# Contiguous column layout for the pre-mix norm, modulation and in-projection; split load of the key weights; shared expert finished before the first routed pass; new opening of the gather and scatter pipeline

A Trainium2 kernel in raw Bass, reviewed for correctness before it was run.

## The reference

~~~python
import math
import jax, jax.numpy as jnp
from jax import lax
import numpy as np
D_MODEL = 1024
BATCH = 1
SEQ = 512
DEPTH = 1
GRID_W = 64
CTX_LEN = 256
ATTN_HEADS = 4
ATTN_QK_DIM = 64
ATTN_V_DIM = 2 * ATTN_QK_DIM
ATTN_WIDTH = ATTN_HEADS * ATTN_V_DIM
QKV_WIDTH = 3 * ATTN_WIDTH
AXIS_DIM = ATTN_QK_DIM // 2
ROPE_THETA = 10000.0
Q_BLOCK = 128
POOL_WIDTH = D_MODEL - ATTN_WIDTH
POOL_WINDOWS = (2, 4, 8, 16)
N_POOL_GROUPS = len(POOL_WINDOWS)
POOL_GROUP = POOL_WIDTH // N_POOL_GROUPS
IN_WIDTH = QKV_WIDTH + POOL_WIDTH
N_EXPERTS = 64
TOP_K = 8
N_GROUPS = 8
TOPK_GROUPS = 4
EXPERT_DIM = 256
SHARED_DIM = 256
ROUTED_SCALE = 2.5
EXPERT_BLOCK = 256
EPS = 1e-6
kernel_name = "hybrid_diffattn_pool_moe_dit_layer"
def rmsnorm(x, g):
    xf = x.astype(jnp.float32)
    y = xf * lax.rsqrt(jnp.mean(xf * xf, axis=-1, keepdims=True) + EPS)
    return (y * g.astype(jnp.float32)).astype(x.dtype)
def adaln(cvec, w, b):
    m = jax.nn.silu(cvec) @ w + b
    return jnp.split(m, 6, axis=-1)
def modulate(h, shift, scale):
    return h * (1.0 + scale) + shift
def axial_rope_tables(rows):
    row = jnp.broadcast_to(jnp.arange(rows)[:, None], (rows, GRID_W)).reshape(-1).astype(jnp.float32)
    col = jnp.broadcast_to(jnp.arange(GRID_W)[None, :], (rows, GRID_W)).reshape(-1).astype(jnp.float32)
    freqs = ROPE_THETA ** (-jnp.arange(0, AXIS_DIM, 2, dtype=jnp.float32) / AXIS_DIM)
    ar = row[:, None] * freqs
    ac = col[:, None] * freqs
    return (jnp.cos(ar), jnp.sin(ar), jnp.cos(ac), jnp.sin(ac))
def rope_axis(x, cos, sin):
    x1, x2 = jnp.split(x, 2, axis=-1)
    cos = cos[None, :, None, :]
    sin = sin[None, :, None, :]
    return jnp.concatenate([x1 * cos - x2 * sin, x2 * cos + x1 * sin], axis=-1)
def rope2d(x, tabs):
    cr, sr, cc, sc = tabs
    out = jnp.concatenate([rope_axis(x[..., :AXIS_DIM], cr, sr), rope_axis(x[..., AXIS_DIM:], cc, sc)], axis=-1)
    return out.astype(x.dtype)
def split_q(pq):
    b, n, _ = pq.shape
    q = pq.reshape(b, n, ATTN_HEADS, 2, ATTN_QK_DIM)
    return q[..., 0, :], q[..., 1, :]
def split_kv(pkv):
    b, n, _ = pkv.shape
    k = pkv[..., :ATTN_WIDTH].reshape(b, n, ATTN_HEADS, 2, ATTN_QK_DIM)
    v = pkv[..., ATTN_WIDTH:].reshape(b, n, ATTN_HEADS, ATTN_V_DIM)
    return k[..., 0, :], k[..., 1, :], v
def bhnd(x):
    return jnp.swapaxes(x, 1, 2)
def diff_lambda(lq1, lk1, lq2, lk2, lam_init):
    f = jnp.float32
    return (jnp.exp(jnp.sum(lq1.astype(f) * lk1.astype(f))) - jnp.exp(jnp.sum(lq2.astype(f) * lk2.astype(f)))
            + lam_init)
def diff_attn(q1, q2, k1, k2, v, lam):
    scale = ATTN_QK_DIM ** -0.5
    s1 = jnp.einsum('bhqd,bhkd->bhqk', q1, k1, preferred_element_type=jnp.float32) * scale
    s2 = jnp.einsum('bhqd,bhkd->bhqk', q2, k2, preferred_element_type=jnp.float32) * scale
    a = jax.nn.softmax(s1, axis=-1) - lam * jax.nn.softmax(s2, axis=-1)
    return jnp.einsum('bhqk,bhkd->bhqd', a.astype(v.dtype), v)
def blocked_diff_attn(q1, q2, k1, k2, v, lam):
    b, h, n, d = q1.shape
    nb = n // Q_BLOCK
    to_blocks = lambda q: jnp.moveaxis(q.reshape(b, h, nb, Q_BLOCK, d), 2, 0)
    o = lax.map(lambda qq: diff_attn(qq[0], qq[1], k1, k2, v, lam), (to_blocks(q1), to_blocks(q2)))
    return jnp.moveaxis(o, 0, 2).reshape(b, h, n, ATTN_V_DIM)
def attn_heads_out(o, g_subln, lam_init):
    o = rmsnorm(o, g_subln) * (1.0 - lam_init)
    b, h, n, dv = o.shape
    return bhnd(o).reshape(b, n, h * dv)
def pool_mix(p, w_pool, b_pool, pool_scale):
    b, n, _ = p.shape
    pf = p.astype(jnp.float32)
    cs = jnp.concatenate([jnp.zeros((b, 1, POOL_WIDTH), jnp.float32), jnp.cumsum(pf, axis=1)], axis=1)
    t = jnp.arange(n)
    outs = []
    for gi, w in enumerate(POOL_WINDOWS):
        lo = jnp.clip(t - w // 2, 0, n)
        hi = jnp.clip(t + (w - w // 2), 0, n)
        sl = slice(gi * POOL_GROUP, (gi + 1) * POOL_GROUP)
        csg = cs[..., sl]
        mean = (csg[:, hi] - csg[:, lo]) / (hi - lo).astype(jnp.float32)[None, :, None]
        outs.append(mean - pf[..., sl])
    d = jnp.stack(outs, axis=2)
    y = jnp.einsum('bngc,gce->bnge', d, w_pool.astype(jnp.float32)).reshape(b, n, POOL_WIDTH) + b_pool
    return (y * pool_scale).astype(p.dtype)
def swiglu(t, wg, wu, wd):
    return (jax.nn.silu(t @ wg) * (t @ wu)) @ wd
def moe_ffn(h, w_router, router_bias, w_e_gate, w_e_up, w_e_down, w_sh_gate, w_sh_up, w_sh_down):
    b, n, d = h.shape
    t = h.reshape(-1, d)
    T = t.shape[0]
    scores = jax.nn.sigmoid((t @ w_router).astype(jnp.float32))
    biased = scores + router_bias.astype(jnp.float32)
    grp = biased.reshape(T, N_GROUPS, N_EXPERTS // N_GROUPS)
    grp_score = lax.top_k(grp, 2)[0].sum(-1)
    _, top_groups = lax.top_k(grp_score, TOPK_GROUPS)
    group_mask = jax.nn.one_hot(top_groups, N_GROUPS, dtype=jnp.float32).sum(1) > 0
    expert_mask = jnp.repeat(group_mask, N_EXPERTS // N_GROUPS, axis=1)
    _, top_e = lax.top_k(jnp.where(expert_mask, biased, -jnp.inf), TOP_K)
    wts = jnp.take_along_axis(scores, top_e, axis=1)
    wts = wts / jnp.sum(wts, axis=-1, keepdims=True) * ROUTED_SCALE
    A = T * TOP_K
    flat_e = top_e.reshape(-1)
    flat_tok = jnp.repeat(jnp.arange(T, dtype=jnp.int32), TOP_K)
    flat_w = wts.reshape(-1)
    order = jnp.argsort(flat_e)
    sorted_e = flat_e[order]
    counts = jnp.bincount(flat_e, length=N_EXPERTS)
    starts = jnp.cumsum(counts) - counts
    padded = ((counts + EXPERT_BLOCK - 1) // EXPERT_BLOCK) * EXPERT_BLOCK
    pends = jnp.cumsum(padded)
    pstarts = pends - padded
    dest = pstarts[sorted_e] + (jnp.arange(A) - starts[sorted_e])
    P = A + N_EXPERTS * EXPERT_BLOCK
    nblk = P // EXPERT_BLOCK
    slot_tok = jnp.full((P,), T, jnp.int32).at[dest].set(flat_tok[order])
    slot_w = jnp.zeros((P,), jnp.float32).at[dest].set(flat_w[order])
    block_e = jnp.minimum(jnp.searchsorted(pends, jnp.arange(nblk) * EXPERT_BLOCK, side='right'), N_EXPERTS - 1)
    t_pad = jnp.concatenate([t, jnp.zeros((1, d), t.dtype)], axis=0)
    def expert_block(args):
        tok, wb, e = args
        xb = t_pad[tok]
        yb = swiglu(xb, w_e_gate[e], w_e_up[e], w_e_down[e])
        return yb * wb[:, None]
    yb = lax.map(expert_block, (slot_tok.reshape(nblk, EXPERT_BLOCK), slot_w.reshape(nblk, EXPERT_BLOCK), block_e))
    routed = jax.ops.segment_sum(yb.reshape(P, d), slot_tok, num_segments=T + 1)[:T]
    shared = swiglu(t, w_sh_gate, w_sh_up, w_sh_down)
    return (routed + shared).astype(h.dtype).reshape(b, n, d)
def setup_inputs(seed: int = 0) -> dict:
    key = jax.random.key(seed)
    ks = jax.random.split(key, 32)
    f32 = jnp.float32
    L, D, E, F, FS = DEPTH, D_MODEL, N_EXPERTS, EXPERT_DIM, SHARED_DIM
    def nrm(k, shape, scale=1.0):
        return jax.random.normal(k, shape, f32) * scale
    def gain(k, shape, s=0.05):
        return 1.0 + s * jax.random.normal(k, shape, f32)
    return {
        "x": nrm(ks[0], (BATCH, SEQ, D)),
        "c": nrm(ks[1], (BATCH, D)),
        "ctx": nrm(ks[2], (BATCH, CTX_LEN, D)),
        "c_ctx": nrm(ks[3], (D,)),
        "w_ada": nrm(ks[4], (L, D, 6 * D), D ** -0.5),
        "b_ada": nrm(ks[5], (L, 6 * D), 0.01),
        "g_pre_mix": gain(ks[6], (L, D)),
        "g_post_mix": gain(ks[7], (L, D)),
        "g_pre_ffn": gain(ks[8], (L, D)),
        "g_post_ffn": gain(ks[9], (L, D)),
        "w_in": nrm(ks[10], (L, D, IN_WIDTH), D ** -0.5),
        "lambda_q1": nrm(ks[11], (L, ATTN_QK_DIM), 0.1),
        "lambda_k1": nrm(ks[12], (L, ATTN_QK_DIM), 0.1),
        "lambda_q2": nrm(ks[13], (L, ATTN_QK_DIM), 0.1),
        "lambda_k2": nrm(ks[14], (L, ATTN_QK_DIM), 0.1),
        "g_subln": gain(ks[15], (L, ATTN_V_DIM)),
        "w_pool": nrm(ks[16], (L, N_POOL_GROUPS, POOL_GROUP, POOL_GROUP), POOL_GROUP ** -0.5),
        "b_pool": nrm(ks[17], (L, POOL_WIDTH), 0.01),
        "pool_scale": gain(ks[18], (L, POOL_WIDTH), 0.1),
        "w_out": nrm(ks[19], (L, D, D), D ** -0.5),
        "w_router": nrm(ks[20], (L, D, E), D ** -0.5),
        "router_bias": nrm(ks[21], (L, E), 0.01),
        "w_e_gate": nrm(ks[22], (L, E, D, F), D ** -0.5),
        "w_e_up": nrm(ks[23], (L, E, D, F), D ** -0.5),
        "w_e_down": nrm(ks[24], (L, E, F, D), F ** -0.5),
        "w_sh_gate": nrm(ks[25], (L, D, FS), D ** -0.5),
        "w_sh_up": nrm(ks[26], (L, D, FS), D ** -0.5),
        "w_sh_down": nrm(ks[27], (L, FS, D), FS ** -0.5),
    }
def reference(x, c, ctx, c_ctx, w_ada, b_ada, g_pre_mix, g_post_mix, g_pre_ffn, g_post_ffn, w_in,
              lambda_q1, lambda_k1, lambda_q2, lambda_k2, g_subln, w_pool, b_pool, pool_scale, w_out,
              w_router, router_bias, w_e_gate, w_e_up, w_e_down, w_sh_gate, w_sh_up, w_sh_down):
    n = x.shape[1]
    rows = n // GRID_W
    tabs = axial_rope_tables(rows)
    ex = lambda m: m[:, None, :]
    for l in range(DEPTH):
        last = l == DEPTH - 1
        lam_init = 0.8 - 0.6 * math.exp(-0.3 * l)
        sh_a, sc_a, g_a, sh_f, sc_f, g_f = adaln(c, w_ada[l], b_ada[l])
        csh_a, csc_a, cg_a, csh_f, csc_f, cg_f = adaln(c_ctx, w_ada[l], b_ada[l])
        lam = diff_lambda(lambda_q1[l], lambda_k1[l], lambda_q2[l], lambda_k2[l], lam_init)
        hx = modulate(rmsnorm(x, g_pre_mix[l]), ex(sh_a), ex(sc_a))
        hc = modulate(rmsnorm(ctx, g_pre_mix[l]), csh_a, csc_a)
        px = hx @ w_in[l]
        q1x, q2x = split_q(px[..., :ATTN_WIDTH])
        k1x, k2x, vx = split_kv(px[..., ATTN_WIDTH:QKV_WIDTH])
        q1x, q2x, k1x, k2x = (rope2d(t, tabs) for t in (q1x, q2x, k1x, k2x))
        k1c, k2c, vc = split_kv(hc @ w_in[l][:, ATTN_WIDTH:QKV_WIDTH])
        k1_all = jnp.concatenate([bhnd(k1c), bhnd(k1x)], axis=2)
        k2_all = jnp.concatenate([bhnd(k2c), bhnd(k2x)], axis=2)
        v_all = jnp.concatenate([bhnd(vc), bhnd(vx)], axis=2)
        att_x = blocked_diff_attn(bhnd(q1x), bhnd(q2x), k1_all, k2_all, v_all, lam)
        att_x = attn_heads_out(att_x, g_subln[l], lam_init)
        pool_x = pool_mix(px[..., QKV_WIDTH:], w_pool[l], b_pool[l], pool_scale[l])
        yx = jnp.concatenate([att_x, pool_x], axis=-1) @ w_out[l]
        x = x + ex(g_a) * rmsnorm(yx, g_post_mix[l])
        if not last:
            q1c, q2c = split_q(hc @ w_in[l][:, :ATTN_WIDTH])
            att_c = diff_attn(bhnd(q1c), bhnd(q2c), bhnd(k1c), bhnd(k2c), bhnd(vc), lam)
            att_c = attn_heads_out(att_c, g_subln[l], lam_init)
            pool_c = pool_mix(hc @ w_in[l][:, QKV_WIDTH:], w_pool[l], b_pool[l], pool_scale[l])
            yc = jnp.concatenate([att_c, pool_c], axis=-1) @ w_out[l]
            ctx = ctx + cg_a * rmsnorm(yc, g_post_mix[l])
        moe_w = (w_router[l], router_bias[l], w_e_gate[l], w_e_up[l], w_e_down[l],
                 w_sh_gate[l], w_sh_up[l], w_sh_down[l])
        hx = modulate(rmsnorm(x, g_pre_ffn[l]), ex(sh_f), ex(sc_f))
        x = x + ex(g_f) * rmsnorm(moe_ffn(hx, *moe_w), g_post_ffn[l])
        if not last:
            hc = modulate(rmsnorm(ctx, g_pre_ffn[l]), csh_f, csc_f)
            ctx = ctx + cg_f * rmsnorm(moe_ffn(hc, *moe_w), g_post_ffn[l])
    return x
_drawn_inputs = setup_inputs
def setup_inputs(seed=0):
    import zlib
    import numpy as np
    out = dict(_drawn_inputs(seed))
    spreads = {}
    factors = {}
    for name, (base, spread) in spreads.items():
        noise = np.random.default_rng([zlib.crc32(name.encode()), seed]).standard_normal(out[name].shape)
        drawn = base * np.exp(spread * noise) if base else spread * noise
        out[name] = __import__('jax').numpy.asarray(drawn.astype(out[name].dtype))
    for name, factor in factors.items():
        out[name] = (out[name] * factor).astype(out[name].dtype)
    return out
~~~

## The kernel before

This version passed the check below.

Parts that the change does not touch are left out, as marked.

~~~python
from contextlib import ExitStack
import concourse.bass as bass
import numpy as np
from concourse import mybir
F32 = mybir.dt.float32
F32R = mybir.dt.float32r
I32 = mybir.dt.int32
U32 = mybir.dt.uint32
ALU = mybir.AluOpType
ACT = mybir.ActivationFunctionType
AX = mybir.AxisListType.X
P = 128
D = 1024
KD = D // P
T = 512
NT = T // P
CTX = 256
NC_ = CTX // P
KEYS = CTX + T
NKEY = KEYS // P
HEADS = 4
E = 64
TOPK = 8
F = 256
FJ = F // P
GRID_W = 64
EPS = 1e-6
LAM_INIT = 0.2
SCALE = 64 ** -0.5
ROUTED_SCALE = 2.5
WINDOWS = (2, 4, 8, 16)
FAR = 8192.0
NE = E + 1
SUB = 64
MAXB = 128
PAIRS = MAXB // 2
FIRST_KS = 3
CW = KD * F
EW = 3 * CW
IOTA = 128
MAGIC = 12582912.0
PAD = 8
TP = T + 2 * PAD
NB = 6
ADDED = 2
C_ID = 0
C_EPS = C_ID + P
FIRST = C_EPS + 1
C_TRI = FIRST
C_ONE = C_TRI + P
C_IOTA = C_ONE + P
C_JLT = C_IOTA + IOTA
C_TOK = C_JLT + 64
C_U = C_TOK + NT
C_HALF = C_U + 1
C_LO = C_HALF + 1
C_FAC = C_LO + P
C_QUART = C_FAC + 64
NCONST = C_QUART + 1
# ... lines 60 to 89 left out
def build(nc, a, hbuf, sums, out):
    with ExitStack() as ctx:
        def sb(name, shape, dt=F32):
            return ctx.enter_context(nc.sbuf_tensor(name, shape, dt))
        def sem(name):
            return ctx.enter_context(nc.semaphore(name))
# ... lines 96 to 110 left out
        with ExitStack() as first:
            def sb1(name, shape, dt=F32):
                return first.enter_context(nc.sbuf_tensor(name, shape, dt))
# ... lines 114 to 118 left out
        with ExitStack() as second:
            def sb2(name, shape, dt=F32):
                return second.enter_context(nc.sbuf_tensor(name, shape, dt))
# ... lines 122 to 124 left out
        with ExitStack() as third:
            def sb3(name, shape, dt=F32):
                return third.enter_context(nc.sbuf_tensor(name, shape, dt))
            acc = sb3("acc", [P, 2, NT, D])
            fscr = sb3("fscr", [P, D])
        psum = ctx.enter_context(nc.psum_tensor("psum", [P, 4096], F32))
# ... lines 131 to 197 left out
        x1b = wring[:, 5 * EW:5 * EW + NT * D].rearrange("p (t n) -> p t n", t=NT)
        sg_sh = rows[:, 2048:2304]
        hmid_sh = rows[:, 2304:2560]
        hT_sh = rows[:, 2560:3072].rearrange("p (b j q) -> p b j q", b=2, j=FJ)
        sg = rows[:, 2048:2304]
        hmid = rows[:, 2304:2560]
        hTb = rows[:, 2560:2816].rearrange("p (j q) -> p j q", j=FJ)
        sc2 = vec[:, 0:16].rearrange("p (k s) -> p k s", s=2)
        c2 = vec[:, 16:32].rearrange("p (s k) -> p s k", s=2)
        gcol = vec[:, 32:40]
        bcol = vec[:, 40:56].rearrange("p (r k) -> p r k", r=2)
        modc = vec[:, 56:88].rearrange("p (r k s) -> p r k s", r=2, s=2)
        ssq = vec[:, 88:94]
        rstd = vec[:, 94:100]
        gsub = vec[:, 100:101]
        bpool = vec[:, 101:105]
        pscale = vec[:, 105:109]
        dots = vec[:, 109:111]
        lam = vec[:, 111:112]
        ossq = vec[:, 120:136]
        orst = vec[:, 136:152]
        yssq = vec[:, 152:156]
        yrst = vec[:, 156:160]
        hssq = vec[:, 160:164]
        hrst = vec[:, 164:168]
        fssq = vec[:, 168:172]
        frst = vec[:, 172:176]
        btab = vec[:, 176:180]
        rsum = vec[:, 180:184]
        srow = vec[:, 184:186]
        s_c = sem("c_loaded")
        s_cst = sem("identity_loaded")
        s_rot = sem("rotation_loaded")
        s_small = sem("small_loaded")
        s_gb = sem("pre_mix_columns_loaded")
        s_x = sem("x_loaded")
        s_ctx = sem("ctx_loaded")
        s_wa = [sem(f"ada_row_loaded{i}") for i in range(KD)]
        s_win = [sem(f"w_in_{n}_loaded") for n in ("k", "q", "pool", "v")]
        s_wrow = [sem(f"ada_half_row_loaded{i}") for i in range(2)]
        s_pz = sem("ada_sums_cleared")
        s_pmul = sem("ada_half_row_times_silu")
        s_brow = sem("b_ada_loaded")
        s_part = [sem(f"ada_half_row_added{i}") for i in range(2)]
        s_ad2 = sem("ada_shift_scale")
        s_ad0 = sem("ada_bank_cleared")
        s_ad2d = sem("ada_shift_scale_kept")
        s_dots = sem("lambda_dots")
# ... lines 246 to 261 left out
        s_adc = sem("ada_columns")
        s_mod = sem("modulated")
        s_ip = sem("in_projection")
        s_ipe = sem("in_projection_evacuated")
        s_rope = sem("rotated")
        s_pd = sem("pool_differences")
# ... lines 268 to 328 left out
        s_sum0 = sem("sums_cleared")
        s_yin = [[sem(f"sums{j}_loaded{i}") for j in range(2)] for i in range(NT)]
        s_comb = sem("sums_added")
        s_last = sem("last_tile_stored")
# ... lines 333 to 339 left out
        NSMALL = 8
        HALF_ROWS = (4, 6, 7, 9, 11, 12, 14, 16)
        UNITS = NT * HEADS
        OUT_POOL = [(j, n) for j in range(HEADS, KD) for n in range(2)]
        def kp(w, n):
            return w.rearrange("(p k) n -> p k n", k=n)
        @block.sync
        def _(sp):
            wada = kp(a["w_ada"][0], KD)
            sp.dma_start(ctx_in, a["ctx"].rearrange("b (c p) d -> p (b c) d", p=P)).then_inc(s_ctx, 16)
            sp.dma_start(xres[:], a["x"].rearrange("b (c p) d -> p (b c) d", p=P)).then_inc(s_x, 16)
            for k in range(KD):
                sp.dma_start(wa[k // 2][:, k % 2, :], wada[:, k, 0:2 * D]).then_inc(s_wa[k], 16)
            win = kp(a["w_in"][0], KD)
            for i, c0 in enumerate((512, 0, 1536, 1024)):
                sp.dma_start(w_in[:, :, c0:c0 + 512], win[:, :, c0:c0 + 512]).then_inc(s_win[i], 16)
            sp.wait_ge(s_tp, NC_ + NT)
            sp.dma_start(wpool, a["w_pool"][0].rearrange("g c e -> c g e")).then_inc(s_wpool, 16)
            for k in range(KD):
                for i in range(2):
                    if k == 0:
                        sp.wait_ge(s_ad2, 1)
                    else:
                        sp.wait_ge(s_part[i], k)
                    sp.dma_start(wrow[i], wada[:, k, 2 * D + 2048 * i:2 * D + 2048 * i + 2048])\
                      .then_inc(s_wrow[i], 16)
                if k == 0:
                    sp.wait_ge(s_pz, 1)
                    sp.dma_start(part[0:1, :], a["b_ada"][0:1, 2 * D:6 * D]).then_inc(s_brow, 16)
            for i, name in enumerate(("g_post_mix", "g_pre_ffn", "g_post_ffn")):
                sp.wait_ge(s_part[i // 2], KD)
                sp.dma_start(grow[:, i, :], a[name].to_broadcast([P, D])).then_inc(s_grow[i], 16)
            sp.wait_ge(s_ip, 22)
            sp.dma_start(w_out, a["w_out"][0].rearrange("(j p) n -> p j n", p=P)).then_inc(s_wout, 16)
            sp.dma_start(w_r, kp(a["w_router"][0], KD)).then_inc(s_wr, 16)
            sp.dma_start(brow[:], a["router_bias"].to_broadcast([P, E])).then_inc(s_rb, 16)
            def load_gate_up(n):
                srcs = ((a["w_e_gate"][0, n - 1], a["w_e_up"][0, n - 1]) if n else (a["w_sh_gate"][0], a["w_sh_up"][0]))
                for u, src in enumerate(srcs):
                    o = (n % NB) * EW + u * CW
                    sp.dma_start(wring[:, o:o + CW], src.rearrange("(p k) f -> p (k f)", k=KD)).then_inc(s_wg[n % NB], 16)
            def load_down(n):
                src = a["w_e_down"][0, n - 1] if n else a["w_sh_down"][0]
                o = (n % NB) * EW + 2 * CW
                sp.dma_start(wring[:, o:o + CW], src.rearrange("(p j) n -> p (j n)", j=FJ)).then_inc(s_wd[n % NB], 16)
            def load(n):
                load_gate_up(n)
# ... lines 387 to 427 left out
            sp.wait_ge(s_wkr, 1)
            load(5)
            arrived(3)
            for n in range(NB, NE):
                gate_up_arrived(n - 2)
                if n > NB:
                    down_arrived(n - 3)
                if n == NB:
                    sp.wait_ge(s_gu, NT)
                    sp.wait_ge(s_gt[0], 64)
                else:
                    if n == NB + 1:
                        sp.wait_ge(s_tab, 1)
                    sp.wait_ge(s_gu, last_gate_up_of(n - NB))
                load_gate_up(n)
                if n == NB + 1:
                    sp.wait_ge(s_dn, NT)
                if n > NB + 1:
                    sp.wait_ge(s_dn, last_down_of(n - 1 - NB))
# ... lines 447 to 467 left out
        def _(pool):
# ... lines 469 to 475 left out
            for i, name in enumerate(("lambda_q1", "lambda_k1", "lambda_q2", "lambda_k2")):
                pool.dma_start(lamv[:, i, :], a[name].to_broadcast([P, 64])).then_inc(s_small, 16)
            pool.wait_ge(s_mod, 2 * KD)
            pool.memset(part, 0.0).then_inc(s_pz, 1)
            pool.wait_ge(s_brow, 16)
            for k in range(KD):
# ... lines 482 to 484 left out
                pool.tensor_tensor(part[:, 2048:], part[:, 2048:], wrow[1], ALU.add).then_inc(s_part[1], 1)
            pool.wait_ge(s_ip, 22)
            pool.memset(zeros, 0.0).then_inc(s_zero, 1)
            hrows = hbuf.rearrange("t (h n) -> (t h) n", h=4)
            def gather(p, q, set_by):
                pool.wait_ge(s_gi, set_by)
                pool.sem_inc(s_pgo, 1)
                for s in range(4):
                    pool.indirect_dma_start(xg[q][:, 256 * s:256 * s + 256], None, hrows,
                                            bass.IndirectOffsetOnAxis(gidx[:, q, s:s + 1].bitcast(U32), 0),
                                            bounds_check=4 * T - 1, oob_is_err=False).then_inc(s_gt[q], 16)
            def scatter(p, q, rows_of_pair, indices_set):
                pool.wait_ge(s_si, indices_set)
                pool.sem_inc(s_pgo, 1)
                pool.indirect_dma_start(sums, bass.IndirectOffsetOnAxis(sidx[:, q:q + 1].bitcast(U32), 0),
                                        rows_of_pair, None, bounds_check=2 * T - 1, oob_is_err=False,
                                        compute_op=ALU.add).then_inc(s_scat, 16)
            def score_of_selected(t):
# ... lines 503 to 507 left out
            pool.wait_ge(s_htp, NT)
            for i in range(2):
                pool.wait_ge(s_hst[i], 16 * NT // 2)
            pool.wait_ge(s_tm, NT)
            gather(0, 0, 1)
            pool.wait_ge(s_sh_st[0], 16)
            gather(1, 1, 1)
            pool.wait_ge(s_sum0, 16)
            pool.wait_ge(s_adre, 8)
            scatter(-3, 0, arow[:, 3], 1)
            for t in range(NT):
                pool.wait_ge(s_sh_st[t], 16)
            nb = pool.value_load(ntab[0:1, 0:1], min_val=E, max_val=MAXB - 1)
            pairs = pool.snap((nb + 1) // 2)
            with pool.Fori(0, pairs, 2) as i:
                for q in range(2):
                    gather(i + (q + 2), q, i + (q + 2))
                    n_landed = pool.snap(i * 16 + (16 * q + 16))
                    pool.wait_ge(s_scat, n_landed)
                    scatter(i + (q - 2), q, ysb[:, q], i + (q + 1))
            turns = pool.snap((pairs + 1) // 2)
            n_landed = pool.snap(turns * 32 + 16)
            pool.wait_ge(s_scat, n_landed)
            n_set = pool.snap(turns * 2 + 1)
            scatter(turns * 2 - 2, 0, ysb[:, 0], n_set)
            n_landed = pool.snap(turns * 32 + 32)
            pool.wait_ge(s_scat, n_landed)
            n_set = pool.snap(turns * 2 + 2)
            scatter(turns * 2 - 1, 1, ysb[:, 1], n_set)
            n_landed = pool.snap(turns * 32 + 48)
            pool.wait_ge(s_scat, n_landed)
# ... lines 539 to 544 left out
            for q in range(2):
                pool.wait_ge(s_gt[q], n_gathered)
        @block.scalar
        def _(act):
            order = [0]
            def then(ins):
                order[0] += 1
                ins.then_inc(s_ca, 1)
                act.wait_ge(s_ca, order[0])
            act.dma_start(c2[:, 0, :], a["c"][0].rearrange("(p k) -> p k", k=KD)).then_inc(s_c, 16)
            act.dma_start(c2[:, 1, :], a["c_ctx"].rearrange("(p k) -> p k", k=KD)).then_inc(s_c, 16)
            act.dma_start(cst[:, 0:FIRST], a["consts"][:, 0:FIRST]).then_inc(s_cst, 16)
            act.dma_start(gcol, a["g_pre_mix"][0].rearrange("(p k) -> p k", k=KD)).then_inc(s_gb, 16)
            act.dma_start(bcol, a["b_ada"][0, 0:2 * D].rearrange("(r p k) -> p r k", r=2, k=KD)).then_inc(s_gb, 16)
            act.wait_ge(s_c, 32)
            act.activation(sc2.rearrange("p k s -> p s k"), c2, ACT.Silu).then_inc(s_silc, 1)
            for t in range(NC_ + NT):
                if t == 0:
                    act.wait_ge(s_ctx, 16)
                if t == NC_:
                    act.wait_ge(s_x, 16)
                src = ctx_in[:, t, :] if t < NC_ else xres[:, t - NC_, :]
                then(act.activation(actT[:, 0:D], src, ACT.Square, accum_out=ssq[:, t:t + 1]))
            act.wait_ge(s_cst, 16)
            act.activation(rstd, ssq, ACT.Sqrt, scale=1.0 / D, bias=cst[:, C_EPS:C_EPS + 1]).then_inc(s_sq, 1)
            def keep_turned(t):
                act.wait_ge(s_tp, t + 1)
                dst = hcT[:, :, t * P:(t + 1) * P] if t < NC_ else hxT[:, :, (t - NC_) * P:(t - NC_ + 1) * P]
                act.copy(dst, pp[t % 2][:, :].rearrange("p (k t) -> p k t", k=KD)).then_inc(s_tev, 1)
            for t in range(NC_ + NT):
                keep_turned(t)
            for n in range(22):
                bank = pp[(n % 4) // 2][:, 512 * (n % 2):512 * (n % 2) + 512]
                act.wait_ge(s_ip, n + 1)
                if n < 4:
                    act.copy(kT[:, n, 0:CTX], bank[:, 0:CTX]).then_inc(s_ipe, 1)
                elif n < 12:
                    if n >= 6:
                        act.wait_ge(s_rope, n - 5)
                    act.copy(raw[:, n % 2, :], bank).then_inc(s_ipe, 1)
                elif n < 16:
                    act.copy(pT[:, n - 12, :], bank).then_inc(s_ipe, 1)
                else:
                    act.copy(vv[:, n - 16, :], bank).then_inc(s_ipe, 1)
                if n in HALF_ROWS:
                    k = HALF_ROWS.index(n)
# ... lines 591 to 649 left out
            def keep_h_turned(t):
                act.wait_ge(s_htp, t + 1)
                act.copy(hTt[t], pp[3].rearrange("p (k t) -> p k t", k=KD)).then_inc(s_hte0, 1)
            def logit_exponentials(t):
                act.wait_ge(s_lg, t + 1)
# ... lines 655 to 657 left out
            def shared_silu(n):
# ... lines 659 to 661 left out
                act.activation(sg_sh, pp[2][:, 512 * (n % 2):512 * (n % 2) + F], ACT.Silu).then_inc(s_sil, 1)
            def shared_keep(n):
                act.wait_ge(s_ht, n + 1)
                if n >= 2:
                    act.wait_ge(s_dn, n - 1)
                act.copy(hT_sh[:, n % 2], pp[1][:, 512:512 + F].rearrange("p (j q) -> p j q", j=FJ)).then_inc(s_hte, 1)
            def shared_rows(n):
                act.wait_ge(s_dn, n + 1)
                if n == 1:
                    act.wait_ge(s_mixed[2], 16)
                if n == 2:
                    act.wait_ge(s_tm, NT)
                act.copy(ysh[n], pp[3 if n == 2 else 0]).then_inc(s_yev, 1)
                act.wait_ge(s_yev, n + 1)
                act.dma_start(sums[n * P:(n + 1) * P, :], ysh[n]).then_inc(s_sh_st[n], 16)
# ... lines 677 to 689 left out
            def copy_down(e, w0):
                act.wait_ge(s_wdn, e + 2)
                for j in range(FJ):
                    act.copy(cur_d[:, j, :], wring[:, bass.ds(w0 + j * D, D)]).then_inc(s_cdn, 1)
            def gather_index(p, q):
                act.wait_ge(s_xte, p - 1)
                act.copy(gidx[:, q, :], slot_g[:, bass.ds((p + 1) * 4, 4)]).then_inc(s_gi, 1)
            def scatter_index(p, q):
                act.copy(sidx[:, q:q + 1], slot_idx[:, bass.ds(p + 1, 1)]).then_inc(s_si, 1)
            keep_heads_turned(0)
            keep_heads_turned(1)
# ... lines 701 to 728 left out
            shared_silu(1)
            shared_keep(0)
            shared_silu(2)
            shared_keep(1)
            place_distances(2)
            shared_rows(0)
            pick_places(2)
            place_distances(3)
            pick_places(3)
            shared_keep(2)
            shared_silu(3)
            shared_rows(1)
            shared_rows(2)
            act.wait_ge(s_idx, 1)
            act.wait_ge(s_tab, 1)
            nb = act.value_load(ntab[0:1, 0:1], min_val=E, max_val=MAXB - 1)
            pairs = act.snap((nb + 1) // 2)
            def keep_y(n, q, scattered):
                act.wait_ge(s_dn, n)
                act.wait_ge(s_scat, scattered)
                act.copy(ysb[:, q], pp[q]).then_inc(s_yev, 1)
            def open_pass(p, q):
                gather_index(p + 2, q)
                w = down_weights(p)
                act.wait_ge(s_gu, p + (NT + 1))
                act.activation(sg, pp[2][:, 512 * q:512 * q + F], ACT.Silu).then_inc(s_sil, 1)
                return w
            def close_pass(p, q, w):
                keep_y(p + (NT + 1), 1 - q, p * 16 + 16)
                scatter_index(p - 1, 1 - q)
                copy_down(*w)
            w = open_pass(0, 0)
            shared_keep(3)
            shared_rows(3)
            act.sem_inc(s_cdn, FJ)
            for n in range(1, NT):
                act.wait_ge(s_sh_st[n], 16)
            act.sem_inc(s_yev, 1)
            scatter_index(-1, 1)
            copy_down(*w)
            w = open_pass(1, 1)
            close_pass(1, 1, w)
            with act.Fori(2, pairs, 2) as i:
                for q in range(2):
                    w = open_pass(i + q, q)
                    close_pass(i + q, q, w)
            turns = act.snap((pairs + 1) // 2)
            n_down = act.snap(turns * 2 + (NT + 1))
            n_scattered = act.snap(turns * 32 + 16)
# ... lines 778 to 782 left out
                act.dma_start(acc[:, 1, t, :], sums[T + t * P:T + (t + 1) * P, :]).then_inc(s_yin[t][1], 16)
            for t in range(NT):
                act.wait_ge(s_comb, t + 1)
                then(act.activation(fscr[:], acc[:, 0, t, :], ACT.Square, accum_out=fssq[:, t:t + 1]))
                act.activation(frst[:, t:t + 1], fssq[:, t:t + 1], ACT.Sqrt, scale=1.0 / D,
                               bias=cst[:, C_EPS:C_EPS + 1]).then_inc(s_frs, 1)
        @block.tensor
        def _(pe):
            pe.wait_ge(s_cst, 16)
            pe.wait_ge(s_silc, 1)
            def ada_rows(kk):
                pe.wait_ge(s_wa[kk], 16)
                if kk == 0:
                    pe.wait_ge(s_ad0, 1)
                cols = wa[kk // 2][:, kk % 2, :].rearrange("p (r q h k) -> p r h k q", r=2, h=2, k=4)
                for n in range(4):
                    last = pe.matmul(pp[2][32 * n:32 * n + 2, 0:512].rearrange("s (k q) -> s k q", k=4), sc2[:, kk, :],
                                     cols[:, n // 2, n % 2], start=(kk == 0), stop=(kk == KD - 1))
                return last
            def turn(t):
                pe.wait_ge(s_xn, t + 1)
                if t >= 2:
                    pe.wait_ge(s_tev, t - 1)
                for k in range(KD):
                    turned = pe.transpose(pp[t % 2][:, k * P:(k + 1) * P], xn[:, t % 4, k, :], ident)
                turned.then_inc(s_tp, 1)
            for kk in range(KD):
                last = ada_rows(kk)
                for t in {3: (0,), 4: (1, 2), 5: (3,), 6: (4, 5)}.get(kk, ()):
                    turn(t)
            last.then_inc(s_ad2, 1)
            pe.wait_ge(s_ad2d, 1)
            for k in range(4):
                last = pe.transpose(pp[3][:, k * P:(k + 1) * P], ada2[:, k * P:(k + 1) * P], ident)
            last.then_inc(s_adc, 1)
            pe.wait_ge(s_tev, NC_ + NT)
            for n in range(22):
                bank = pp[(n % 4) // 2][:, 512 * (n % 2):512 * (n % 2) + 512]
                if n in (0, 4, 12, 16):
                    pe.wait_ge(s_win[(0, 4, 12, 16).index(n)], 16)
                if n >= 4:
                    pe.wait_ge(s_ipe, n - 3)
                for k in range(KD):
                    if n == 0:
                        pe.wait_ge(s_mod, k + 1)
                    elif n == 4:
                        pe.wait_ge(s_mod, KD + k + 1)
                    if n < 4:
                        o, l, r = bank[:, 0:CTX], w_in[:, k, 512 + n * P:512 + (n + 1) * P], hcT[:, k, :]
                    elif n < 16:
                        c0 = (n - 4) * P if n < 12 else 1536 + (n - 12) * P
                        o, l, r = bank, w_in[:, k, c0:c0 + P], hxT[:, k, :]
                    else:
                        i = n - 16
                        l = hcT[:, k, i * P:(i + 1) * P] if i < NC_ else hxT[:, k, (i - NC_) * P:(i - NC_ + 1) * P]
                        o, r = bank, w_in[:, k, 1024:1536]
                    last = pe.matmul(o, l, r, start=(k == 0), stop=(k == KD - 1))
                last.then_inc(s_ip, 1)
            def pool_products():
                pe.wait_ge(s_wpool, 16)
# ... lines 843 to 856 left out
            def scores(u):
                if u == 0:
                    pe.wait_ge(s_rope, 8)
                    pe.wait_ge(s_ipe, 22)
                if u == 1:
                    pe.wait_ge(s_poolout, 2)
                if u >= 2:
                    pe.wait_ge(s_exp, 2 * (u - 1))
                t, h = divmod(u, HEADS)
                for s, c0, n in ((0, 0, 512), (1, 0, 256), (1, 256, 512), (0, 512, 256)):
                    o0 = 2 * KEYS * (u % 2) + KEYS * s + c0
                    if (s, c0) == (0, 512):
# ... lines 869 to 982 left out
            def table_rows():
                pe.wait_ge(s_bt, 1)
                pe.matmul(pp[1][0:1, 0:P], btab[:, 0:1], ident, start=True, stop=True).then_inc(s_btr, 1)
            def slot_table(c):
                pe.wait_ge(s_ab, c + 1)
# ... lines 988 to 1002 left out
            def shared_gate_up(n, ks):
# ... lines 1004 to 1012 left out
                if ks[-1] == KD - 1:
                    last.then_inc(s_gu, 1)
            def shared_hidden(n):
                pe.wait_ge(s_hm, n + 1)
                if n:
                    pe.wait_ge(s_hte, n)
                for j in range(FJ):
                    last = pe.transpose(pp[1][:, 512 + j * P:512 + (j + 1) * P], hmid_sh[:, j:F:FJ], ident)
                last.then_inc(s_ht, 2 if n == NT - 1 else 1)
            def shared_down(n):
                pe.wait_ge(s_hte, n + 1)
                if n == 2:
# ... lines 1025 to 1030 left out
                for m in range(2):
                    for j in range(FJ):
                        last = pe.matmul(o[:, 512 * m:512 * m + 512], hT_sh[:, n % 2, j, :],
                                         w[:, j, 512 * m:512 * m + 512], start=(j == 0), stop=(j == FJ - 1))
                last.then_inc(s_dn, 2 if n == NT - 1 else 1)
            def weights_of(p):
                e = pe.value_load(tab[0:1, bass.ds(p * 2 + 2, 1)], min_val=0, max_val=E - 1)
# ... lines 1038 to 1050 left out
            def down(copied, q, e, w0):
                pe.wait_ge(s_wdn, e + 2)
                for j in range(FJ):
                    pe.wait_ge(s_cdn, copied + j)
                    for m in range(2):
                        for g in range(2):
                            last = pe.matmul(pp[q][SUB * g:SUB * g + SUB, 512 * m:512 * m + 512],
                                             hTb[:, j, SUB * g:SUB * g + SUB],
                                             cur_d[:, j, 512 * m:512 * m + 512] if g else
                                             wring[:, bass.ds(w0 + (2 * CW + j * D + 512 * m), 512)],
                                             start=(j == 0), stop=(j == FJ - 1))
                last.then_inc(s_dn, 1)
            def turn_hidden(q):
                for j in range(FJ):
                    last = pe.transpose(pp[3][:, 512 * q + j * P:512 * q + (j + 1) * P], hmid[:, j:F:FJ], ident)
                last.then_inc(s_ht, 1)
            shared_gate_up(0, range(KD))
# ... lines 1068 to 1071 left out
            shared_gate_up(1, range(4, KD))
            shared_hidden(0)
            shared_gate_up(2, range(0, 3))
            ranks()
            shared_gate_up(2, range(3, KD))
            shared_hidden(1)
            shared_down(0)
            shared_gate_up(3, range(0, 3))
            slot_table(0)
            shared_gate_up(3, range(3, 4))
            shared_hidden(2)
            slot_table(1)
            slot_table(2)
            table_rows()
            slot_table(3)
            shared_gate_up(3, range(4, 5))
            quarters()
            shared_gate_up(3, range(5, KD))
            shared_down(1)
            shared_down(2)
            pe.wait_ge(s_tab, 1)
            nb = pe.value_load(ntab[0:1, 0:1], min_val=E, max_val=MAXB - 1)
            pairs = pe.snap((nb + 1) // 2)
            def open_pass(p, q, w):
                pe.wait_ge(s_xte, p + 1)
                pe.wait_ge(s_w, w[0] + 2)
                gate_up(p, q, w[1])
            def full_pass(p, q, before, w):
                pe.wait_ge(s_hm, p + NT)
                turn_hidden(1 - q)
                open_pass(p, q, w)
                pe.wait_ge(s_hte, p + NT)
                pe.wait_ge(s_yev, p + (NT - 1))
                down(p * 2 + 1, 1 - q, *before)
            w0 = weights_of(0)
            pe.wait_ge(s_hm, NT)
            open_pass(0, 0, w0)
            shared_hidden(3)
            shared_down(3)
            w1 = weights_of(1)
            pe.wait_ge(s_yev, NT - 1)
            full_pass(1, 1, w0, w1)
            with pe.Fori(2, pairs, 2) as i:
                before = weights_of(i - 1)
                w = weights_of(i)
                full_pass(i, 0, before, w)
                w1 = weights_of(i + 1)
                full_pass(i + 1, 1, w, w1)
            turns = pe.snap((pairs + 1) // 2)
            n_down = pe.snap(turns * 2 + NT)
            pe.wait_ge(s_hm, n_down)
# ... lines 1123 to 1128 left out
        def _(dve):
# ... lines 1130 to 1132 left out
                ins.then_inc(s_cd, 1)
                dve.wait_ge(s_cd, order[0])
            dve.memset(pp[2][:, 0:512], 0.0).then_inc(s_ad0, 1)
            dve.wait_ge(s_sq, 1)
            then(dve.reciprocal(rstd, rstd))
            for t in range(NC_ + NT):
                src = ctx_in[:, t, :] if t < NC_ else xres[:, t - NC_, :]
                if t >= 4:
                    dve.wait_ge(s_tp, t - 3)
                dve.tensor_scalar(xn[:, t % 4], src.rearrange("p (q k) -> p k q", k=KD), rstd[:, t:t + 1], None,
                                  ALU.mult).then_inc(s_xn, 1)
            dve.wait_ge(s_ad2, 1)
            dve.tensor_copy(ada2, pp[2][:, 0:512]).then_inc(s_ad2d, 1)
            dve.wait_ge(s_gb, 32)
            dve.wait_ge(s_adc, 1)
            for r in range(2):
                turned = pp[3][:, 0:512].rearrange("p (k r h j) -> p r h k j", k=4, r=2, h=2)[:, r, :, :, 0:2]
                then(dve.tensor_tensor(modc[:, r].rearrange("p (h k) s -> p h k s", h=2), turned,
                                       bcol[:, r, :].rearrange("p (h k s) -> p h k s", h=2, s=1)
                                       .to_broadcast([P, 2, 4, 2]), ALU.add))
            then(dve.scalar_tensor_tensor(modc[:, 1], modc[:, 1], 1.0,
                                          gcol.rearrange("p (k s) -> p k s", s=1).to_broadcast([P, KD, 2]),
                                          ALU.add, ALU.mult))
            dve.wait_ge(s_tev, NC_ + NT)
            for s, x in ((1, hcT), (0, hxT)):
                for k in range(KD):
                    dve.tensor_scalar(x[:, k, :], x[:, k, :], modc[:, 1, k, s:s + 1], modc[:, 0, k, s:s + 1],
                                      ALU.mult, ALU.add).then_inc(s_mod, 1)
            dve.wait_ge(s_mod, 2 * KD)
            mask = [(i + 16) % 32 for i in range(32)]
            cos, sin = rope[:, 0:T], rope[:, T:2 * T]
            dve.wait_ge(s_rot, 16)
            def add_half_row(k):
                if k == 0:
                    dve.wait_ge(s_brow, 16)
                else:
                    dve.wait_ge(s_part[0], k)
                dve.wait_ge(s_wrow[0], 16 * (k + 1))
                dve.scalar_tensor_tensor(part[:, 0:2048], wrow[0], sc2[:, k, 0:1], part[:, 0:2048],
                                         ALU.mult, ALU.add).then_inc(s_part[0], 1)
            for n in range(4, 12):
                h = (n - 4) % HEADS
                dst = qT[:, h, :] if n < 8 else kT[:, h, CTX:]
                r = raw[:, n % 2, :]
                dve.wait_ge(s_ipe, n + 1)
                then(dve.stream_shuffle(swp, r, mask))
                then(dve.tensor_tensor(dst, r, cos, ALU.mult))
# ... lines 1180 to 1189 left out
            for g, w in enumerate(WINDOWS):
                p = pT[:, g, :]
                dve.wait_ge(s_ipe, 13 + g)
                cur, nxt = sumA, sumB
                then(dve.memset(cur, 0.0))
# ... lines 1195 to 1272 left out
            def score_maxima(u):
# ... lines 1274 to 1277 left out
                then(dve.tensor_reduce(mx[:, u % 2], psum[:, c0:c0 + 2 * KEYS].rearrange("p (s n) -> p s n", s=2), AX, ALU.max))
                dve.tensor_scalar(nmx[:, u % 2], mx[:, u % 2], -SCALE, None, ALU.mult).then_inc(s_nmx, 1)
            def difference(u):
                e = e12[u % 3]
# ... lines 1282 to 1300 left out
            def expert_input(t):
# ... lines 1302 to 1304 left out
                then(dve.scalar_tensor_tensor(h, xres[:, t, :], hrst[:, t:t + 1], arow[:, 2], ALU.mult, ALU.mult))
                dve.tensor_tensor(h, h, arow[:, 1], ALU.add).then_inc(s_h, 1)
            score_maxima(0)
            for cc in range(4):
# ... lines 1309 to 1368 left out
            then(dve.scalar_tensor_tensor(slo, sblk, -float(P), p8, ALU.mult, ALU.add))
            dve.tensor_scalar(nslo, slo, -1.0, None, ALU.mult).then_inc(s_slo, 1)
            weights_of_selected(0, NT)
            dve.wait_ge(s_wkr, 1)
# ... lines 1373 to 1387 left out
            def onehots(c):
                if c >= 2:
                    dve.wait_ge(s_tm, c - 1)
                def col(v, n):
                    return v[:, c * TOPK:(c + 1) * TOPK].rearrange("p (k a) -> p k a", a=1).to_broadcast([P, TOPK, n])
                def row(c0, n):
                    return cst[:, c0:c0 + n].rearrange("p (a n) -> p a n", a=1).to_broadcast([P, TOPK, n])
                b = place2[c % 2]
# ... lines 1396 to 1407 left out
            then(dve.tensor_reduce(btab[:, 0:1], done, AX, ALU.add))
            dve.tensor_scalar(btab[:, 0:1], btab[:, 0:1], float(E - 1), None, ALU.min).then_inc(s_bt, 1)
            dve.wait_ge(s_tm, NT)
            then(dve.tensor_copy(vraw, pp[3][:, 0:2 * PAIRS]))
# ... lines 1412 to 1432 left out
            def turn_block(q, gathered):
                dve.wait_ge(s_gt[q], gathered)
                dve.transpose(xT[:, q].rearrange("p k (s r) -> p s k r", s=4),
                              xg[q].rearrange("p (s r k) -> p s k r", s=4, k=KD)).then_inc(s_xte, 1)
# ... lines 1437 to 1476 left out
_INS = ["x", "c", "ctx", "c_ctx", "w_ada", "b_ada", "g_pre_mix", "g_post_mix", "g_pre_ffn", "g_post_ffn", "w_in",
        "lambda_q1", "lambda_k1", "lambda_q2", "lambda_k2", "g_subln", "w_pool", "b_pool", "pool_scale", "w_out",
        "w_router", "router_bias", "w_e_gate", "w_e_up", "w_e_down", "w_sh_gate", "w_sh_up", "w_sh_down"]
def kernel(**inputs):
# ... lines 1481 to 1484 left out
    for name in _INS:
        arr = np.ascontiguousarray(inputs[name])
        arrays[f"in_{name}"] = arr
        aps[name] = nc.dram_tensor(f"in_{name}", arr.shape, mybir.dt.from_np(arr.dtype), kind="ExternalInput").ap()
    arrays["in_consts"], arrays["in_rope"] = constants()
    aps["rope"] = nc.dram_tensor("in_rope", (P, 2 * T), F32, kind="ExternalInput").ap()
    aps["consts"] = nc.dram_tensor("in_consts", (P, NCONST), F32, kind="ExternalInput").ap()
    out = nc.dram_tensor("out_y", (1, T, D), F32, kind="ExternalOutput").ap()
    hbuf = nc.dram_tensor("h_rows", (T, D), F32, kind="Internal").ap()
    sums = nc.dram_tensor("expert_sums", (2 * T, D), F32, kind="Internal").ap()
# ... lines 1495 to 1498 left out
~~~

## The change

The change lets the start of the layer read memory contiguously. Feature d of the pre-mix path becomes k*128+q, the gain and bias columns arrive as 24 contiguous rows that TensorE turns, and the key weights come in two halves so that the projection starts on the first half. In the expert part, the fourth shared tile is finished before the routed passes open. The GpSimd queue issues its three empty scatters and gathers 2 and 3 ahead of its loop, which now starts at 2.

~~~diff
--- before.py
+++ after.py
@@ -203,8 +203,10 @@
         hmid = rows[:, 2304:2560]
         hTb = rows[:, 2560:2816].rearrange("p (j q) -> p j q", j=FJ)
         sc2 = vec[:, 0:16].rearrange("p (k s) -> p k s", s=2)
         c2 = vec[:, 16:32].rearrange("p (s k) -> p s k", s=2)
+        gbrow = counts[0:3 * KD].rearrange("p a e -> p (a e)")[:, 0:P]
+        gbcol = vec[:, 32:56]
         gcol = vec[:, 32:40]
         bcol = vec[:, 40:56].rearrange("p (r k) -> p r k", r=2)
         modc = vec[:, 56:88].rearrange("p (r k s) -> p r k s", r=2, s=2)
         ssq = vec[:, 88:94]
@@ -229,12 +231,14 @@
         s_cst = sem("identity_loaded")
         s_rot = sem("rotation_loaded")
         s_small = sem("small_loaded")
         s_gb = sem("pre_mix_columns_loaded")
+        s_gbt = sem("pre_mix_columns_turned")
+        s_gbk = sem("pre_mix_columns_kept")
         s_x = sem("x_loaded")
         s_ctx = sem("ctx_loaded")
         s_wa = [sem(f"ada_row_loaded{i}") for i in range(KD)]
-        s_win = [sem(f"w_in_{n}_loaded") for n in ("k", "q", "pool", "v")]
+        s_win = [sem(f"w_in_{n}_loaded") for n in ("k", "q", "pool", "v", "k_later_rows")]
         s_wrow = [sem(f"ada_half_row_loaded{i}") for i in range(2)]
         s_pz = sem("ada_sums_cleared")
         s_pmul = sem("ada_half_row_times_silu")
         s_brow = sem("b_ada_loaded")
@@ -349,11 +353,15 @@
             sp.dma_start(ctx_in, a["ctx"].rearrange("b (c p) d -> p (b c) d", p=P)).then_inc(s_ctx, 16)
             sp.dma_start(xres[:], a["x"].rearrange("b (c p) d -> p (b c) d", p=P)).then_inc(s_x, 16)
             for k in range(KD):
                 sp.dma_start(wa[k // 2][:, k % 2, :], wada[:, k, 0:2 * D]).then_inc(s_wa[k], 16)
-            win = kp(a["w_in"][0], KD)
+            win = a["w_in"][0].rearrange("(k p) n -> p k n", k=KD)
             for i, c0 in enumerate((512, 0, 1536, 1024)):
-                sp.dma_start(w_in[:, :, c0:c0 + 512], win[:, :, c0:c0 + 512]).then_inc(s_win[i], 16)
+                if i:
+                    sp.dma_start(w_in[:, :, c0:c0 + 512], win[:, :, c0:c0 + 512]).then_inc(s_win[i], 16)
+                else:
+                    sp.dma_start(w_in[:, 0:4, c0:c0 + 512], win[:, 0:4, c0:c0 + 512]).then_inc(s_win[0], 16)
+                    sp.dma_start(w_in[:, 4:KD, c0:c0 + 512], win[:, 4:KD, c0:c0 + 512]).then_inc(s_win[4], 16)
             sp.wait_ge(s_tp, NC_ + NT)
             sp.dma_start(wpool, a["w_pool"][0].rearrange("g c e -> c g e")).then_inc(s_wpool, 16)
             for k in range(KD):
                 for i in range(2):
@@ -433,9 +441,8 @@
                 if n > NB:
                     down_arrived(n - 3)
                 if n == NB:
                     sp.wait_ge(s_gu, NT)
-                    sp.wait_ge(s_gt[0], 64)
                 else:
                     if n == NB + 1:
                         sp.wait_ge(s_tab, 1)
                     sp.wait_ge(s_gu, last_gate_up_of(n - NB))
@@ -513,14 +520,18 @@
             pool.wait_ge(s_sh_st[0], 16)
             gather(1, 1, 1)
             pool.wait_ge(s_sum0, 16)
             pool.wait_ge(s_adre, 8)
-            scatter(-3, 0, arow[:, 3], 1)
+            for p in range(-3, 0):
+                scatter(p, 0, arow[:, 3], 1)
+            gather(2, 0, 2)
+            gather(3, 1, 3)
             for t in range(NT):
                 pool.wait_ge(s_sh_st[t], 16)
+            pool.wait_ge(s_tab, 1)
             nb = pool.value_load(ntab[0:1, 0:1], min_val=E, max_val=MAXB - 1)
             pairs = pool.snap((nb + 1) // 2)
-            with pool.Fori(0, pairs, 2) as i:
+            with pool.Fori(2, pairs, 2) as i:
                 for q in range(2):
                     gather(i + (q + 2), q, i + (q + 2))
                     n_landed = pool.snap(i * 16 + (16 * q + 16))
                     pool.wait_ge(s_scat, n_landed)
@@ -553,16 +564,18 @@
                 act.wait_ge(s_ca, order[0])
             act.dma_start(c2[:, 0, :], a["c"][0].rearrange("(p k) -> p k", k=KD)).then_inc(s_c, 16)
             act.dma_start(c2[:, 1, :], a["c_ctx"].rearrange("(p k) -> p k", k=KD)).then_inc(s_c, 16)
             act.dma_start(cst[:, 0:FIRST], a["consts"][:, 0:FIRST]).then_inc(s_cst, 16)
-            act.dma_start(gcol, a["g_pre_mix"][0].rearrange("(p k) -> p k", k=KD)).then_inc(s_gb, 16)
-            act.dma_start(bcol, a["b_ada"][0, 0:2 * D].rearrange("(r p k) -> p r k", r=2, k=KD)).then_inc(s_gb, 16)
+            act.dma_start(gbrow[0:KD, :], a["g_pre_mix"][0].rearrange("(k q) -> k q", k=KD)).then_inc(s_gb, 16)
+            act.dma_start(gbrow[KD:3 * KD, :], a["b_ada"][0, 0:2 * D].rearrange("(k q) -> k q", k=2 * KD)).then_inc(s_gb, 16)
             act.wait_ge(s_c, 32)
             act.activation(sc2.rearrange("p k s -> p s k"), c2, ACT.Silu).then_inc(s_silc, 1)
             for t in range(NC_ + NT):
                 if t == 0:
                     act.wait_ge(s_ctx, 16)
                 if t == NC_:
+                    act.wait_ge(s_gbt, 1)
+                    act.copy(gbcol, pp[3][:, 512:512 + 3 * KD]).then_inc(s_gbk, 1)
                     act.wait_ge(s_x, 16)
                 src = ctx_in[:, t, :] if t < NC_ else xres[:, t - NC_, :]
                 then(act.activation(actT[:, 0:D], src, ACT.Square, accum_out=ssq[:, t:t + 1]))
             act.wait_ge(s_cst, 16)
@@ -737,9 +750,11 @@
             pick_places(3)
             shared_keep(2)
             shared_silu(3)
             shared_rows(1)
+            shared_keep(3)
             shared_rows(2)
+            shared_rows(3)
             act.wait_ge(s_idx, 1)
             act.wait_ge(s_tab, 1)
             nb = act.value_load(ntab[0:1, 0:1], min_val=E, max_val=MAXB - 1)
             pairs = act.snap((nb + 1) // 2)
@@ -757,10 +772,8 @@
                 keep_y(p + (NT + 1), 1 - q, p * 16 + 16)
                 scatter_index(p - 1, 1 - q)
                 copy_down(*w)
             w = open_pass(0, 0)
-            shared_keep(3)
-            shared_rows(3)
             act.sem_inc(s_cdn, FJ)
             for n in range(1, NT):
                 act.wait_ge(s_sh_st[n], 16)
             act.sem_inc(s_yev, 1)
@@ -788,14 +801,16 @@
                                bias=cst[:, C_EPS:C_EPS + 1]).then_inc(s_frs, 1)
         @block.tensor
         def _(pe):
             pe.wait_ge(s_cst, 16)
+            pe.wait_ge(s_gb, 32)
+            pe.transpose(pp[3][:, 512:512 + 3 * KD], gbrow, ident[0:3 * KD, 0:3 * KD]).then_inc(s_gbt, 1)
             pe.wait_ge(s_silc, 1)
             def ada_rows(kk):
                 pe.wait_ge(s_wa[kk], 16)
                 if kk == 0:
                     pe.wait_ge(s_ad0, 1)
-                cols = wa[kk // 2][:, kk % 2, :].rearrange("p (r q h k) -> p r h k q", r=2, h=2, k=4)
+                cols = wa[kk // 2][:, kk % 2, :].rearrange("p (r h k q) -> p r h k q", r=2, h=2, k=4)
                 for n in range(4):
                     last = pe.matmul(pp[2][32 * n:32 * n + 2, 0:512].rearrange("s (k q) -> s k q", k=4), sc2[:, kk, :],
                                      cols[:, n // 2, n % 2], start=(kk == 0), stop=(kk == KD - 1))
                 return last
@@ -807,30 +822,36 @@
                     turned = pe.transpose(pp[t % 2][:, k * P:(k + 1) * P], xn[:, t % 4, k, :], ident)
                 turned.then_inc(s_tp, 1)
             for kk in range(KD):
                 last = ada_rows(kk)
-                for t in {3: (0,), 4: (1, 2), 5: (3,), 6: (4, 5)}.get(kk, ()):
+                for t in {2: (0,), 3: (1, 2), 4: (3,), 5: (4,), 6: (5,)}.get(kk, ()):
                     turn(t)
             last.then_inc(s_ad2, 1)
             pe.wait_ge(s_ad2d, 1)
             for k in range(4):
                 last = pe.transpose(pp[3][:, k * P:(k + 1) * P], ada2[:, k * P:(k + 1) * P], ident)
             last.then_inc(s_adc, 1)
             pe.wait_ge(s_tev, NC_ + NT)
-            for n in range(22):
+            for h in range(2):
+                pe.wait_ge(s_win[4 * h], 16)
+                for n in range(4):
+                    for k in range(4 * h, 4 * h + 4):
+                        if n == 0:
+                            pe.wait_ge(s_mod, k + 1)
+                        last = pe.matmul(pp[n // 2][:, 512 * (n % 2):512 * (n % 2) + CTX],
+                                         w_in[:, k, 512 + n * P:512 + (n + 1) * P], hcT[:, k, :],
+                                         start=(k == 0), stop=(k == KD - 1))
+                    if h:
+                        last.then_inc(s_ip, 1)
+            for n in range(4, 22):
                 bank = pp[(n % 4) // 2][:, 512 * (n % 2):512 * (n % 2) + 512]
-                if n in (0, 4, 12, 16):
+                if n in (4, 12, 16):
                     pe.wait_ge(s_win[(0, 4, 12, 16).index(n)], 16)
-                if n >= 4:
-                    pe.wait_ge(s_ipe, n - 3)
+                pe.wait_ge(s_ipe, n - 3)
                 for k in range(KD):
-                    if n == 0:
-                        pe.wait_ge(s_mod, k + 1)
-                    elif n == 4:
+                    if n == 4:
                         pe.wait_ge(s_mod, KD + k + 1)
-                    if n < 4:
-                        o, l, r = bank[:, 0:CTX], w_in[:, k, 512 + n * P:512 + (n + 1) * P], hcT[:, k, :]
-                    elif n < 16:
+                    if n < 16:
                         c0 = (n - 4) * P if n < 12 else 1536 + (n - 12) * P
                         o, l, r = bank, w_in[:, k, c0:c0 + P], hxT[:, k, :]
                     else:
                         i = n - 16
@@ -1088,8 +1109,10 @@
             quarters()
             shared_gate_up(3, range(5, KD))
             shared_down(1)
             shared_down(2)
+            shared_hidden(3)
+            shared_down(3)
             pe.wait_ge(s_tab, 1)
             nb = pe.value_load(ntab[0:1, 0:1], min_val=E, max_val=MAXB - 1)
             pairs = pe.snap((nb + 1) // 2)
             def open_pass(p, q, w):
@@ -1105,10 +1128,8 @@
                 down(p * 2 + 1, 1 - q, *before)
             w0 = weights_of(0)
             pe.wait_ge(s_hm, NT)
             open_pass(0, 0, w0)
-            shared_hidden(3)
-            shared_down(3)
             w1 = weights_of(1)
             pe.wait_ge(s_yev, NT - 1)
             full_pass(1, 1, w0, w1)
             with pe.Fori(2, pairs, 2) as i:
@@ -1138,13 +1159,13 @@
             for t in range(NC_ + NT):
                 src = ctx_in[:, t, :] if t < NC_ else xres[:, t - NC_, :]
                 if t >= 4:
                     dve.wait_ge(s_tp, t - 3)
-                dve.tensor_scalar(xn[:, t % 4], src.rearrange("p (q k) -> p k q", k=KD), rstd[:, t:t + 1], None,
+                dve.tensor_scalar(xn[:, t % 4], src.rearrange("p (k q) -> p k q", k=KD), rstd[:, t:t + 1], None,
                                   ALU.mult).then_inc(s_xn, 1)
             dve.wait_ge(s_ad2, 1)
             dve.tensor_copy(ada2, pp[2][:, 0:512]).then_inc(s_ad2d, 1)
-            dve.wait_ge(s_gb, 32)
+            dve.wait_ge(s_gbk, 1)
             dve.wait_ge(s_adc, 1)
             for r in range(2):
                 turned = pp[3][:, 0:512].rearrange("p (k r h j) -> p r h k j", k=4, r=2, h=2)[:, r, :, :, 0:2]
                 then(dve.tensor_tensor(modc[:, r].rearrange("p (h k) s -> p h k s", h=2), turned,
~~~

## The check

The check is the build for the chip, then a run in the instruction-level simulator with its race detector on. The run must end, and the outputs must be finite and agree with the reference within bounds. The ways it can end:

A. it passes
B. a data race: two accesses to the same memory (SBUF, PSUM or DRAM) that nothing orders, a PSUM bank conflict among them
C. a semaphore race: a wait that different increments can meet, or an increment or clear that is not ordered with a wait and can change what the wait sees
D. deadlock or hang: instructions wait on each other for ever, whether the build finds the cycle, the simulator stops, or the run times out
E. NaN or inf turns up in an output or on the way
F. wrong values: finite, but they differ from the reference by more than the check allows
G. a read of memory that was never written or still holds another tile's data, or an access out of bounds
H. the build refuses the kernel: no space, an operand or instruction that the hardware rules do not allow, or a check of the builder such as low-precision accumulation
I. the chip stops the program with an error

## The review, before the run

**Scatter prologue (least trusted).** The old code issued `scatter(-3, 0, arow[:, 3], 1)`. Its loop then waited for `s_scat` 16 before scatter -2 and 32 before scatter -1, so one scatter was in flight at a time. Now `for p in range(-3, 0): scatter(p, 0, arow[:, 3], 1)` issues three with no `s_scat` wait between them. Each adds 16 to the same semaphore.

- GpSimd's first loop wait is at i=2, q=0: 2*16+16 = 48, which is all three. That wait is unambiguous.
- ScalarE was not changed in its waits on `s_scat`. `close_pass(1, 1, w)` calls `keep_y(p + (NT + 1), 1 - q, p * 16 + 16)`, a wait for `s_scat` >= 32.
- With three unordered DMAs of 16 each, any two of them, or parts of all three, can meet 32. The Trainium skill's DMA page (Bandwidth & Descriptors) warns of exactly this sharing: completion is not FIFO, and later DMAs can fill an earlier one's count.
- No visible line orders ScalarE after all three completions. GpSimd's wait for 48 follows `gather(4, 0, 4)`, which needs `s_gi` 4 from `open_pass(2)`, after `close_pass(1)`.

**`sidx[:, 0]`.** The same place has a data hazard. Scatter -1 used to read column 1 and now reads column 0. After the wait for 32, `scatter_index(p - 1, 1 - q)` at p=1 writes column 0. Only two completions are required, while three scatters read that column. An order through gather 2 in the hidden VectorE code could cover the index read, but none is visible. In time the scatters finish long before, so values should be right; this is a matter for the race detector.

The rest of the code separates such cases. There is one semaphore per `s_wa`, `s_sh_st` and `s_yin` transfer, and a new `s_win[4]` for the second half of the key weights. Shared DMA semaphores such as `s_gt`, `s_gb` and `s_c` are waited on for their full total.

**Scatter targets.** The dummy indices appear out of bounds. Scatter -3 was already unordered with the later stores into `sums` in the passing version, so overlap on `sums` is not new.

**Loop counts.** The loop loses one trip and the prologue gains two scatters: 48 + 32*(turns-1) = 16 + 32*turns, matching the tail. `pairs` is at least 32. The `s_pgo` total at i=2 is unchanged, and no count needs more than before. The `ntab` read gains `pool.wait_ge(s_tab, 1)`. Gathers 2 and 3 still wait for `s_gi` 2 and 3, which follow the turns of blocks 0 and 1.

**Layout.** `xn`, `win`, the `ada_rows` columns and the gain and bias rows all use d = k*128+q. The contraction of `c` with `w_ada` keeps its own p*8+k order on both sides. These are consistent.

**Gain and bias turn.** [24,128] against a 24x24 identity gives [128,24] at `pp[3]` column 512, a bank apart from the `ada2` turn. The chain is `s_gb` 32, `s_gbt`, `s_gbk`. `counts` is used later, after VectorE has waited for `s_gbk`.

**Split projection.** Four accumulation groups stay open in four different banks. `start` is set only at k=0 and `s_ip` rises only in the second half. Waits on `s_win[0]`, `s_win[4]`, `s_mod` and `s_ipe` match.

**Shared tile 3.** TensorE does `shared_hidden(3)`, `shared_down(3)`; ScalarE does `shared_keep(3)`, `shared_rows(2)`, `shared_rows(3)`. No cycle is visible. `s_ht` and `s_dn` still reach 5, and `s_yev` reaches 4 and then 5. The earlier write of `ysh[3]` could meet an alias in hidden code, a smaller risk.

**Removed `s_gt[0]` wait on sync.** Slot 0's gate and up weights are free at `s_gu` >= NT, so this wait looks like pacing only.

Chances: A 0.20, B 0.25, C 0.42, D 0.05, E 0.01, F 0.03, G 0.02, H 0.01, I 0.01.

Forecast: C

## The result

The version failed with a semaphore race.

~~~text
SemaphoreRace: Activation (I-2655) waits for semaphore $230 scattered >= 32, which can be met by Pool (I-1989) (incremented it to 16), Pool (I-1994) (incremented it to 32) and also by Pool (I-1994) (incremented it to 32), Pool (I-1999) (incremented it to 48): on hardware the wait may pass after either.
~~~

## The repair

A later version passed the same check. Against the failing version:

~~~diff
--- before.py
+++ after.py
@@ -515,22 +515,23 @@
             pool.wait_ge(s_htp, NT)
             for i in range(2):
                 pool.wait_ge(s_hst[i], 16 * NT // 2)
             pool.wait_ge(s_tm, NT)
             gather(0, 0, 1)
             pool.wait_ge(s_sh_st[0], 16)
             gather(1, 1, 1)
             pool.wait_ge(s_sum0, 16)
             pool.wait_ge(s_adre, 8)
-            for p in range(-3, 0):
-                scatter(p, 0, arow[:, 3], 1)
-            gather(2, 0, 2)
-            gather(3, 1, 3)
+            scatter(-3, 0, arow[:, 3], 1)
+            for p in range(2):
+                gather(p + 2, p, p + 2)
+                pool.wait_ge(s_scat, 16 * p + 16)
+                scatter(p - 2, p, arow[:, 3], p + 1)
             for t in range(NT):
                 pool.wait_ge(s_sh_st[t], 16)
             pool.wait_ge(s_tab, 1)
             nb = pool.value_load(ntab[0:1, 0:1], min_val=E, max_val=MAXB - 1)
             pairs = pool.snap((nb + 1) // 2)
             with pool.Fori(2, pairs, 2) as i:
                 for q in range(2):
                     gather(i + (q + 2), q, i + (q + 2))
                     n_landed = pool.snap(i * 16 + (16 * q + 16))
~~~

## Why

**The fault.** The failing version replaced one empty scatter by three issued back to back: `for p in range(-3, 0):` with `scatter(p, 0, arow[:, 3], 1)`. Inside `scatter`, the only wait is `pool.wait_ge(s_si, indices_set)`. All three calls pass 1, so no call waits for the one before it to land. Each indirect DMA ends in `.then_inc(s_scat, 16)`.

**The count.** These are the first three calls of `scatter` on GpSimd. In program order they bring `s_scat` to 16, 32 and 48. Those are the totals the message gives for I-1989, I-1994 and I-1999, so the three instructions are p = -3, -2 and -1.

The wait is on ScalarE. `close_pass(1, 1, w)` calls `keep_y(p + (NT + 1), 1 - q, p * 16 + 16)`, and with p = 1 the last argument is 32. `close_pass` in the loop starts at p = 2 and waits for 48 or more, so this call is the one with 32.

With three transfers of 16 in flight, 32 can come from the first and second or, as the message says, from the second and third. The wait therefore does not say which scatters have landed.

GpSimd's own next wait on `s_scat`, for 48 at i = 2, needs all three and is unambiguous. It cannot help ScalarE. It stands behind `gather(4, 0, 4)`, whose index ScalarE supplies in `open_pass(2)`, after `close_pass(1)`.

**Why the version before passed.** Its loop began at 0. Trip 0 waited for 16 before scatter -2 and for 32 before scatter -1. When 32 was reached, only the first two scatters had been issued.

**The repair.** It writes that trip out by hand before the loop. The line that removes the message is `pool.wait_ge(s_scat, 16 * p + 16)`. It waits for 16 before scatter -2 and for 32 before scatter -1. Scatter -1 can no longer contribute to 32, so the ScalarE wait has one meaning. This cures the order itself, since one scatter at a time is in flight.

`scatter(p - 2, p, arow[:, 3], p + 1)` also moves scatter -1 to column 1 of `sidx`, with `s_si` at 2. The message does not mention this, but it matters. After its wait for 32, `scatter_index(p - 1, 1 - q)` at p = 1 writes column 0. If scatter -1 still read column 0, it would be issued at the same count of 32 that releases that write. Waits alone, with column 0 kept, would on the visible lines leave that read and write unordered (not run).

Moving gathers 2 and 3 between the scatters restores the order of the loop body. Gather 2 then stands behind neither new wait, and gather 3 behind the wait for 16 but not the wait for 32. The message does not require it.

The loop still starts at 2 and the source is still `arow[:, 3]`, so neither is at fault. The column layout, the turned gain and bias rows, the split key weights, the early fourth shared tile and the removed `s_gt[0]` wait are all unchanged in the version that passed.

**Not settled.** The run does not show whether the checker would also have reported the `sidx` column. Whether the omitted lines ordered that read is not shown. Nothing shows whether any value was ever wrong.

## On a chip

The mechanism is real on the chip: the Trainium skill's DMA page (Bandwidth & Descriptors) says that two DMAs in flight on one semaphore can fill each other's count, and that a wait can then pass before the earlier transfer has landed. The harm to be seen in the visible code is ScalarE rewriting `sidx[:, 0]` before scatter -1 has read it, which could add `arow[:, 3]` to live rows of `sums`. That needs no mixed count: 32 from the first two scatters already leaves scatter -1 uncovered. Whether the timing ever allows that, or an omitted line prevents it, is not shown.

## The review in hindsight

The review forecast C and named the very wait. The deciding step was to leave the engine that issues the scatters and look at an unchanged wait on another: "ScalarE was not changed", with `close_pass(1, 1, w)` waiting for 32 while three scatters of 16 were in flight. It then closed one way out by showing that GpSimd's wait for 48 comes after `close_pass(1)`. It also saw that scatter -1 had moved to column 0 of `sidx`, which the repair puts back.

One claim was unsupported: "In time the scatters finish long before, so values should be right." No timing and no line shown supports it. The skill's account of shared semaphores gave reason to leave the values open.

## What to carry to other kernels

When a change issues several DMAs ahead on one semaphore, list every wait on that semaphore in every engine, including those the change did not touch. For each, check whether a transfer beyond the ones it counts can be issued before those have all landed; a wait for the full total does not by itself cover a wait elsewhere for part of it. When a loop trip is peeled, carry over its waits and its buffer index along with its transfers.
